# A change to a kernel

A Trainium2 kernel in raw Bass. Each change is traced through the code before it is run; then its result is given, and at the end why.

## The inputs

From the reference program:

~~~python
D_MODEL = 1024
BATCH = 1
SEQ = 256
DEPTH = 2
N_MIXERS = 2
HEAD_DIM = 64
N_HEADS = D_MODEL // HEAD_DIM
ATTN_WIDTH = N_HEADS * HEAD_DIM
ROPE_THETA = 10000.0
NORM_EPS = 1e-6
NSA_KV_HEADS = 2
NSA_GROUP = N_HEADS // NSA_KV_HEADS
NSA_KV_WIDTH = NSA_KV_HEADS * HEAD_DIM
NSA_BRANCHES = 3
CMP_LEN = 32
CMP_STRIDE = 16
CMP_HIDDEN = 256
SLC_LEN = 64
SLC_TOP = 16
WIN_LEN = 512
NSA_IN = ATTN_WIDTH + 6 * NSA_KV_WIDTH + ATTN_WIDTH + NSA_BRANCHES * N_HEADS
SLC_Q_BLOCK = 32
WIN_Q_BLOCK = 128
DIL_PATTERNS = ((128, 1), (512, 4), (2048, 16))
DIL_GROUP_HEADS = (N_HEADS - 2 * (N_HEADS // 3), N_HEADS // 3, N_HEADS // 3)
DIL_IN = 4 * ATTN_WIDTH
DIL_Q_BLOCK = 32
CHUNK = 64
Q_BLOCK = 128
NEG_INF = -1e30
LN_EPS = 1e-5
RMS_EPS = 1e-6
MLA_HEADS = 8
MLA_Q_RANK = 384
MLA_KV_RANK = 256
MLA_NOPE = 64
MLA_ROPE = 32
MLA_V = 64
SWA_HEADS = 8
SWA_KV_HEADS = 2
SWA_WINDOW = 128
SWA_LEFT_CHUNKS = SWA_WINDOW // CHUNK
FOX_HEADS = 8
CK_HEADS = 8
CK_LEFT_CHUNKS = 8
def setup_inputs(seed=0):
    out = dict(first_inputs(seed))
    for name, value in second_inputs(seed + 1).items():
        if name != "x":
            out[name + "_2"] = value
    return out
def setup_inputs(seed=0):
    import zlib
    import numpy as np
    out = dict(_drawn_inputs(seed))
    spreads = {}
    factors = {'norm_g': 4.83,
     'ada_b': 4.11,
     'nsa_pe_k': 8.0,
     'nsa_pe_v': 8.0,
     'nsa_ck_w1': 3.87,
     'nsa_ck_w2': 3.81,
     'ab_q_norm_2': 8.0,
     'ab_kv_norm_2': 8.0,
     'ab_sinks_2': 8.0,
     'cd_rel_bias_2': 7.991}
    for name, (base, spread) in spreads.items():
        noise = np.random.default_rng([zlib.crc32(name.encode()), seed]).standard_normal(out[name].shape)
        drawn = base * np.exp(spread * noise) if base else spread * noise
        out[name] = jnp.asarray(drawn.astype(out[name].dtype))
    for name, factor in factors.items():
        out[name] = (out[name] * factor).astype(out[name].dtype)
    return out
~~~

## The kernel

This version passes the check below. Parts that the changes do not touch are left out, as marked.

~~~python
from contextlib import ExitStack
import numpy as np
import concourse.bass as bass
from concourse import mybir
P = 128
D = 1024
T = 256
NT = T // P
KT = D // P
H = 16
DH = 64
HALF = DH // 2
SLOTS = 2
SLOT = 3072
ADA_C, ADA_W = 8, 384
ADA_EARLY = 6
ADA_PE = 4
NSA_C, NSA_W = 8, 358
DIL_C, DIL_W = 16, 256
AB_C, AB_W = 4, 360
# ... lines 21 to 27 stand in the diff
EPS_RMS = 1e-6
EPS_LN = 1e-5
ALPHA = 4.0 ** 0.25
SCALE = DH ** -0.5
# ... lines 32 to 48 left out
class Tally:
    def __init__(self, eng, own):
        self.eng, self.own, self.n, self.turns = eng, own, {}, None
    def mark(self, ins, sem):
        ins.then_inc(sem, 1)
        self.n[sem.name] = self.n.get(sem.name, 0) + 1
    def done(self, ins, sem=None):
        sem = self.own if sem is None else sem
# ... lines 57 to 72 left out
    shape = list(a.shape)
    shape[axis] = n
    return a.broadcast_to(shape)
def two_stacks(nc, a, out):
    with ExitStack() as ctx:
        def sem(name):
            return ctx.enter_context(nc.semaphore(name))
# ... lines 80 to 83 left out
        def sb(name, shape, dt=F32, over=None, skip=0):
# ... lines 85 to 93 left out
        tok = sb("tok", [P, NT, D])
# ... lines 95 to 107 left out
        acc = sb("acc", [P, 2, ADA_W], over="probT")
# ... lines 109 to 114 left out
        mod0 = sb("mod0", [P, 3 * D])
# ... lines 116 to 143 left out
        G = [ctx.enter_context(nc.psum_tensor(f"G{i}", [P, 512], F32)) for i in range(4)]
        S = [ctx.enter_context(nc.psum_tensor(f"S{i}", [P, 512], F32)) for i in range(2)]
        TB = [ctx.enter_context(nc.psum_tensor(f"T{i}", [P, 512], F32)) for i in range(2)]
# ... lines 147 to 161 left out
        blkT = u[:, 1, 2864:2864 + 960].rearrange("p (v c g n) -> p v c g n", v=2, c=16, g=2)
# ... lines 163 to 166 left out
        landed = [sem(f"slot{i}_landed") for i in range(SLOTS)]
        hi_done, lo_done = sem("hi_done"), sem("lo_done")
        used = sem("used")
        x_loaded, tab_loaded, small_loaded = sem("x_loaded"), sem("tab_loaded"), sem("small_loaded")
        ident_loaded = sem("ident_loaded")
        c_loaded, c_ready, cb_ready = sem("c_loaded"), sem("c_ready"), sem("cb_ready")
        mod0_loaded, mod1_loaded, swa_loaded, ck_loaded = (sem(n) for n in ("mod0_loaded", "mod1_loaded", "swa_loaded", "ck_loaded"))
        vec_loaded, vec_used = [sem("vec0_loaded"), sem("vec1_loaded")], sem("vec_used")
        consts_set, stored = sem("consts_set"), sem("stored")
        mod1_used, swa_used = sem("mod1_used"), sem("swa_used")
        dve_step, act_step, pool_step = sem("dve_step"), sem("act_step"), sem("pool_step")
        early_landed = [sem(f"early{m}_landed") for m in range(ADA_EARLY)]
        early, late = stage("ada_early", "summed full taken"), stage("ada_late", "begun summed full taken")
        norm = stage("norm", "var rstd ready")
        turn = stage("turn", "turned taken low")
        out_ready = sem("out_ready")
        proj = {n: stage(n, "full taken") for n in ("nsa_in", "dil_in", "ab_in", "uq", "ukv", "cd_in")}
        outp = stage("outp", "full taken")
        ffn = [stage(f"ffn{i}", "gu_hi gu_lo dn_hi dn_lo gu_full silu_done hidden high act_ready") for i in range(2)]
        att = stage("att", "scores maxes probs turns turned pv outs")
        nsa_s = stage("nsa", "pos_turned pos_taken cmp_sub cmp_summed kc_ready blocks hidden hidden_act hid_turned hid_taken hid8 kv_full kcT_ready vbd scored cmp_exp cmp_prob cmp_turned cmp_taken cmp_out rot_ready keys_ready gates_exp silu")
        dil_s = stage("dil", "rot_ready lse_in lse_out silu")
        ab_s = stage("ab", "c_ready nope rot_ready")
        cd_s = stage("cd", "f_in f_exp f_ln f_ready cum aug_ready flipped bias_ready")
# ... lines 191 to 209 stand in the diff
            return ring[:, n % SLOTS, 0:cols]
        def tiles_of(n, k, w):
            return slot_of(n, k * w).rearrange("p (k w) -> p k w", k=k)
        def wait_landed(eng, n, more=0):
            eng.wait_ge(landed[n % SLOTS], more * 16 + 16 * (n // SLOTS + 1))
        def norm_ready(i):
            return 2 * (i + 1 if i < 3 else i - 1)
        block = ctx.enter_context(nc.Block())
        group_of = {}
        for name, n0 in first.items():
# ... lines 220 to 294 stand in the diff
            pe.wait_ge(late["summed"], c + 1)
            if c > 0:
                pe.wait_ge(late["taken"], c)
            pe.matmul(bank[:, 0:ADA_W], ones[:], late_parts(c), start=True, stop=True).then_inc(late["full"], 1)
# ... lines 299 to 301 left out
        def plan_turn(name, groups, split=False):
# ... lines 303 to 306 left out
        def turned_all(name):
            groups, _, t0, l0, split = turns[name]
            return (turn["low"], l0 + len(groups)) if split else (turn["taken"], t0 + sum(len(takes) for _, takes in groups))
        def turned_tile(name, t):
            _, _, _, l0, _ = turns[name]
# ... lines 312 to 314 left out
        def turn_src(g, take):
            rows, cols, dst, n = take
            return TB[g % 2][rows[0]:rows[1], cols[0]:cols[1]].rearrange("p (n c) -> p n c", n=n)[:, :, P - dst.shape[2]:]
        def turn_pe(pe, name, ready=None, tile=None):
            groups, _, t0, l0, split = turns[name]
            for g, (srcs, takes) in of_tile(groups, tile):
# ... lines 321 to 324 left out
                for n, (src, width) in enumerate(srcs):
                    ins = pe.transpose(TB[g % 2][0:width, n * P:(n + 1) * P], src, ident)
# ... lines 327 to 333 left out
        def turn_low(dve, name, tile=None):
            groups, _, t0, _, _ = turns[name]
            for g, (srcs, takes) in of_tile(groups, tile):
                dve.wait_ge(turn["taken"], t0 + g + 1)
                rows, cols, dst, n = takes[0]
                low = dst_low[name][g]
                dve.tensor_tensor(low, turn_src(g, takes[0]), dst.bitcast(F32), ALU.subtract).then_inc(turn["low"], 1)
        def rotate(tl, dst, src, c, s, n, half, t, scratch, ready=None):
# ... lines 342 to 352 left out
        def rows_to(dst, src, per=4, width=P, t_n=NT):
# ... lines 354 to 367 left out
        def att_pe(pe, name, between=None):
            jobs, b0 = att_jobs[name], att_base[name]
            n = len(jobs)
            for i in range(n + 3):
                if i < n:
                    q, k, _, _ = jobs[i]
                    if i >= 2:
                        pe.wait_ge(att["maxes"], 2 * (b0 + i - 1))
                    pe.matmul(S[i % 2][:, 0:P], q[:, 0:P], k[:, 0:P], start=True, stop=True)
                    pe.matmul(S[i % 2][:, P:SW], q[:, P:T], k[:, 0:T], start=True, stop=True).then_inc(att["scores"], 1)
                    if between is not None:
                        between(i)
                if 2 <= i < n + 2:
                    j = i - 2
                    pe.wait_ge(att["probs"], 2 * (b0 + j) + 2)
                    if j >= 2:
                        pe.wait_ge(att["turned"], b0 + j - 1)
                    for b in range(3):
                        ins = pe.transpose(TB[j % 2][:, b * P:(b + 1) * P], prob[:, j % 3, 1 + b * P:1 + (b + 1) * P], ident)
                    ins.then_inc(att["turns"], 1)
                if i >= 3:
                    j = i - 3
                    v = jobs[j][2]
                    pe.wait_ge(att["turned"], b0 + j + 1)
                    if j >= 3:
                        pe.wait_ge(att["outs"], b0 + j - 2)
                    o = G[j % 3]
                    pt = probT[:, j % 3, :]
                    pe.matmul(o[:, 0:P], pt[:, 0:P], v[0], start=True, stop=True)
                    pe.matmul(o[:, P:2 * P], pt[:, P:2 * P], v[0], start=True, stop=False)
                    pe.matmul(o[:, P:2 * P], pt[:, 2 * P:SW], v[1], start=False, stop=True).then_inc(att["pv"], 1)
        def att_dve(dve, tl, name, bias_of, scale_of, take, sink=None, between=None):
# ... lines 400 to 478 left out
        qaug = tok[:, :, 0:8 * FOXW]
        kaug = rotk[:, :, 0:8 * FOXW]
        cd_rot = (rows_to(qT, blocks_of(qaug, FOXW), width=FOXW) + rows_to(kT, blocks_of(kaug, FOXW), width=FOXW)
                  + rows_to(q2T, blocks_of(u[:, :, 1544:2056])) + rows_to(q2T[:, 4:8, :], blocks_of(u[:, :, 2056:2568])))
        for name, groups in (("h0", turn_full), ("nsa_kc", nsa_kc), ("nsa_plain", nsa_plain), ("nsa_rot", nsa_rot), ("o0", turn_full),
                             ("h1", turn_full), ("dil_rot", dil_rot), ("o1", turn_full), ("x0", turn_resid), ("ab_c", ab_c),
# ... lines 485 to 490 stand in the diff
            pool.memset(ones[:], 1.0).then_inc(consts_set, 1)
            pool.memset(kc2[:], 0.0).then_inc(consts_set, 1)
            pool.wait_ge(consts_set, 3)
            tl = Tally(pool, pool_step)
            def load_vec(v):
                if v >= 2:
                    pool.wait_ge(vec_used, v - 1)
                pool.dma_start(vec[:, v % 2, :], a["vecs"][v:v + 1, :].rearrange("a d -> (a d)").partition_broadcast(P)).then_inc(vec_loaded[v % 2], 16)
            def rstd_of(i):
                for t in range(NT):
                    pool.wait_ge(norm["var"], 2 * i + t + 1)
                    pool.tensor_tensor(rstd[:, t:t + 1], var[:, t:t + 1], mhalf[:, t:t + 1], ALU.pow).then_inc(norm["rstd"], 1)
            def rotate_all(dst, lo, scratch, ready):
                for t in range(NT):
                    rotate(tl, dst[:, t, :].rearrange("p (h d) -> p h d", h=H), u[:, t, lo:lo + D].rearrange("p (h d) -> p h d", h=H),
                           cos, sin, H, HALF, t, scratch, ready)
            load_vec(0)
            rstd_of(0)
            load_vec(1)
            load_vec(2)
            for dst, src in ((mod1[:], a["ada_b"][1:2, :]), (mod0[:, ADA_EARLY * ADA_W:], a["ada_b"][0:1, ADA_EARLY * ADA_W:])):
# ... lines 512 to 522 stand in the diff
                for k in range(LATE_DVE, KT):
                    tl.done(pool.tensor_tensor(late_term, w[:, k, :], csil[:, k:k + 1].broadcast_to([P, ADA_W]), ALU.mult))
                    tl.done(pool.tensor_tensor(part, part, late_term, ALU.add), late["summed"] if k == KT - 1 else None)
            rstd_of(1)
            for dst, lo in ((tok, 0), (rotk, D)):
                pool.wait_ge(proj["dil_in"]["taken"], 2 * ((lo + D) // DIL_W))
# ... lines 529 to 542 left out
            for lo, base in ((0, P), (P, 0), (2 * P, P)):
                pool.dma_start(b8[:, :, lo:lo + P], bass.AP(tensor=rev.tensor, offset=base, ap=[[1, P], [rev.shape[1], 8], [1, P]])).then_inc(ck_loaded, 16)
# ... lines 545 to 552 left out
        def _(pe):
# ... lines 554 to 557 left out
            def gemm_chunk(name, st, m, j, w, n_k=KT, before_tile=None):
# ... lines 559 to 561 left out
                for t in range(NT):
                    if before_tile is not None:
                        before_tile(t)
                    for k in range(n_k):
                        ins = split_products(G[(j % 2) * 2 + t][:, 0:w], hTh[:, k, t * P:(t + 1) * P], hTl[:, k, t * P:(t + 1) * P],
# ... lines 567 to 598 left out
            def ffn_pe(name, st):
                def gate_up(b, s):
                    pe.wait_ge(st["gu_lo"], s + 1)
                    for part in range(2):
                        bank = S[b][:, part * T:(part + 1) * T]
                        for k in range(KT):
# ... lines 605 to 607 left out
                            ins = pe.matmul(bank, wlo[b][:, at], hTh[:, k, :], start=False, stop=(k == KT - 1))
                    ins.then_inc(st["gu_full"], 1)
                def down(b, s, start, stop):
                    pe.wait_ge(st["dn_lo"], s + 1)
                    pe.wait_ge(st["act_ready"], s + 1)
                    for t in range(NT):
                        for half in range(2):
                            at = slice(2 * KT * P + half * 512, 2 * KT * P + (half + 1) * 512)
                            ts = slice(t * P, (t + 1) * P)
                            ins = split_products(G[2 * t + half][:], acth[:, b, ts], actl[:, b, ts], whi[b][:, at], wlo[b][:, at], start, stop)
# ... lines 618 to 621 left out
                with pe.Fori(0, (FF_STEPS - 2) // 2) as i:
                    for j in range(2):
                        s = i * 2 + (1 + j)
                        pe.wait_ge(st["hidden"], s)
# ... lines 626 to 628 left out
            def norm_tiles(i, per_tile=2):
                def ready(g):
                    if g % per_tile == 0:
                        pe.wait_ge(norm["ready"], norm_ready(i) - 1 + g // per_tile)
# ... lines 633 to 635 left out
            for m in range(ADA_EARLY):
                if m >= 2:
                    pe.wait_ge(early["taken"], m - 1)
                bank = S[m % 2][:, 0:ADA_W]
                pe.wait_ge(early_landed[m], 16)
# ... lines 641 to 643 left out
                pe.wait_ge(early["summed"], m + 1)
                pe.matmul(bank, ones[:], acc[:, m % 2, :], start=False, stop=True).then_inc(early["full"], 1)
            pe.wait_ge(ident_loaded, 16)
            st = proj["nsa_in"]
            for m in range(NSA_C):
# ... lines 649 to 656 stand in the diff
                        ins = pe.transpose(TB[0][:, v * 16:(v + 1) * 16], pe_rows[:, v, :], ident[0:16, 0:16])
                    ins.then_inc(nsa_s["pos_turned"], 1)
# ... lines 659 to 672 stand in the diff
            turn_pe(pe, "nsa_plain")
            pe.wait_ge(nsa_s["hidden_act"], 2)
            for v in range(2):
                for mh in range(2):
                    at = (2 * v + mh) * 2 * NCMP
                    ins = pe.transpose(G[3][:, at:at + 2 * NCMP], hidr[:, v, mh * P:(mh + 1) * P], ident[0:2 * NCMP, 0:2 * NCMP])
            ins.then_inc(nsa_s["hid_turned"], 1)
            pe.wait_ge(nsa_s["hid_taken"], 1)
            for mh in range(2):
                ins = pe.matmul(S[0][:, 0:2 * NCMP], w2[:, mh, 0:P], hid[:, 0, mh, :], start=(mh == 0), stop=(mh == 1))
            ins.then_inc(nsa_s["kv_full"], 1)
            pe.wait_ge(*turned_all("nsa_plain"))
            pe.wait_ge(nsa_s["kcT_ready"], 4)
            for t in range(NT):
                for pr in range(H // 2):
                    ins = pe.matmul(G[2 * t + pr // 4][:, (pr % 4) * P:(pr % 4 + 1) * P], q2T[:, pr, t * P:(t + 1) * P],
                                    kc2[:, pr // 4, :], start=True, stop=True)
            ins.then_inc(nsa_s["scored"], 1)
            pe.wait_ge(nsa_s["hid8"], 4)
            for g in range(2):
                for mh in range(2):
                    ins = pe.matmul(S[1][0:8 * NCMP, g * DH:(g + 1) * DH], hid8[:, g, mh, :], w2[:, mh, P:3 * DH],
                                    start=(mh == 0), stop=(mh == 1))
            ins.then_inc(nsa_s["kv_full"], 1)
# ... lines 697 to 699 left out
            pe.wait_ge(*turned_all("nsa_rot"))
            pe.wait_ge(nsa_s["cmp_prob"], 1)
            for b in range(4):
                ins = pe.transpose(TB[0][0:8 * NCMP, b * P:(b + 1) * P], sc[:, b * 8:(b + 1) * 8, :], ident)
            ins.then_inc(nsa_s["cmp_turned"], 1)
            pe.wait_ge(nsa_s["cmp_taken"], 1)
            pe.wait_ge(nsa_s["vbd"], 2)
# ... lines 707 to 719 stand in the diff
            project_out(1, "dil_out")
            gemm("ab_in", proj["ab_in"], AB_C, AB_W, 0, "x0", norm_tiles(2))
            pe.wait_ge(ab_s["c_ready"], 1)
            turn_pe(pe, "ab_c")
            pe.wait_ge(*turned_all("ab_c"))
            pe.wait_ge(proj["ab_in"]["taken"], 2 * AB_C)
            wide("uq", proj["uq"], 0, 3, 384)
            pe.wait_ge(proj["uq"]["taken"], 4)
            wide("ukv", proj["ukv"], 3, 2, 512)
            pe.wait_ge(ab_s["rot_ready"], 1)
            pe.wait_ge(ab_s["nope"], 4)
            pe.wait_ge(proj["ukv"]["taken"], 4)
            turn_pe(pe, "ab_rot")
            pe.wait_ge(*turned_all("ab_rot"))
# ... lines 734 to 736 left out
            pe.wait_ge(*turned_all("f0"))
            ffn_pe("ffn0", ffn[0])
            gemm("cd_in", proj["cd_in"], CD_C, CD_W, 0, "x1", norm_tiles(6))
            pe.wait_ge(proj["cd_in"]["taken"], 2 * CD_C)
            pe.wait_ge(ck_loaded, 48)
            for h in range(8):
                if h >= 4:
                    pe.wait_ge(cd_s["bias_ready"], h - 3)
                pe.matmul(G[h % 4][:, 0:SW], table("flip"), bias8[:, h * SW:(h + 1) * SW], start=True, stop=True).then_inc(cd_s["flipped"], 1)
# ... lines 746 to 749 left out
            pe.matmul(S[0][:, 8:16], ones[:], f[:, 0:8], start=False, stop=True).then_inc(cd_s["cum"], 1)
            pe.wait_ge(cd_s["aug_ready"], 1)
            pe.wait_ge(proj["cd_in"]["taken"], 2 * CD_C)
            turn_pe(pe, "cd_rot")
            pe.wait_ge(*turned_all("cd_rot"))
# ... lines 755 to 757 left out
            pe.wait_ge(*turned_all("f1"))
            ffn_pe("ffn1", ffn[1])
        @block.scalar
        def _(sc_e):
            tl = Tally(sc_e, act_step)
            sc_e.dma_start(csil, a["c"]).then_inc(c_loaded, 16)
# ... lines 764 to 776 stand in the diff
                sc_e.copy(whi[(k0 + j) % 2][:, 0:cols], raw).then_inc(hi_done, 1)
            def take_chunk(name, st, q, j, w):
                at = q * (2 * w) + j * w
                for t in range(NT):
                    if t == 0:
                        sc_e.wait_ge(st["full"], q * 2 + j + 1)
                    else:
                        sc_e.wait_ge(used, q * 2 + (split0[name] + j + 1))
                    dst = u[:, t, at:at + w] if isinstance(at, int) else u[:, t, bass.ds(at, w)]
                    sc_e.copy(dst, G[j * 2 + t][:, 0:w]).then_inc(st["taken"], 1)
# ... lines 787 to 820 left out
            def ffn_act(name, turn_name, st):
                n0, k0 = first[name], split0[name]
# ... lines 823 to 833 left out
                def silu(q, b):
                    sc_e.wait_ge(st["gu_full"], q * 2 + b + 1)
                    sc_e.activation(sil[:, b, :], S[b][:, 0:T], ACT.Silu).then_inc(st["silu_done"], 1)
                def high_act(q, b):
                    sc_e.wait_ge(st["hidden"], q * 2 + b + 1)
                    sc_e.copy(acth[:, b, :], act[:, b, :]).then_inc(st["high"], 1)
# ... lines 840 to 852 left out
                    silu(q, 0)
                    high_act(q, 0)
                    high_dn(q, 1)
# ... lines 856 to 862 stand in the diff
                sc_e.wait_ge(nsa_s["hidden"], 2 * v + 2)
                sc_e.activation(hidr[:, v, :], S[v][0:2 * NCMP, 0:256], ACT.Silu).then_inc(nsa_s["hidden_act"], 1)
            sc_e.wait_ge(early["full"], ADA_EARLY)
            nsa_high(0)
            sc_e.dma_start(tab[:, P:], a["tables"][:, P:]).then_inc(tab_loaded, 16)
            for dst, src in ((q_gain, a["q_norm"]), (kv_gain, a["kv_norm"]), (sinks, a["sinks"]), (forget, a["b_forget"])):
                sc_e.dma_start(dst, src.partition_broadcast(P)).then_inc(small_loaded, 16)
# ... lines 870 to 937 left out
            sc_e.activation(fox[:, 1, :], fox[:, 1, :], ACT.Ln, bias=1.0).then_inc(cd_s["f_ln"], 1)
# ... lines 939 to 944 left out
        def _(dve):
            tl = Tally(dve, dve_step)
            done = tl.done
            TT, STT, TS = dve.tensor_tensor, dve.scalar_tensor_tensor, dve.tensor_scalar
            def note(signal):
                done(dve.tensor_copy(scm[:, 0:1], mv[:, 0, 0:1]), signal)
            def ada_sum(raw, m):
                w = raw[:, 0:KT * ADA_W].rearrange("p (k w) -> p k w", k=KT)
                part = acc[:, m % 2, :]
                done(TS(part, w[:, ADA_PE, :], csil[:, ADA_PE:ADA_PE + 1], None, ALU.mult))
                for k in range(ADA_PE + 1, KT):
                    done(STT(part, w[:, k, :], csil[:, k:k + 1], part, ALU.mult, ALU.add), early["summed"] if k == KT - 1 else None)
            def ada_take(m):
# ... lines 958 to 965 stand in the diff
            def moments(src, t, pieces, layer_norm, eps):
                for c, piece in enumerate(src):
                    done(dve.bn_stats(bstat[:, t, c, :], piece))
                done(dve.bn_aggr(mv[:, t, :], bstat[:, t, 0:pieces, :]))
                v, mean = var[:, t:t + 1], mv[:, t, 0:1]
                if layer_norm:
                    done(TS(v, mv[:, t, 1:2], eps, None, ALU.add), norm["var"])
# ... lines 973 to 984 left out
            def ada_norm(i, mod, t):
                done(TT(tok[:, t, :], x[:, t, :], mod[:, D:2 * D], ALU.mult))
                dve.wait_ge(norm["rstd"], 2 * i + t + 1)
                done(STT(tok[:, t, :], tok[:, t, :], rstd[:, t:t + 1], mod[:, 0:D], ALU.mult, ALU.add), norm["ready"])
            def layer_norm(i, g, b, pieces, t):
                moments([], t, pieces, True, EPS_LN)
                done(STT(x[:, t, :], x[:, t, :], mv[:, t, 0:1], g, ALU.subtract, ALU.mult))
                dve.wait_ge(norm["rstd"], 2 * i + t + 1)
# ... lines 993 to 997 left out
            def project_out(i, name, gatev, between, finish, turn_name):
                turn_low(dve, f"o{i}")
                low(name, 0, 1, KT * OUT_W)
                for m in range(OUT_C):
                    for t in range(NT):
# ... lines 1003 to 1006 left out
                        cols = slice(m * OUT_W, (m + 1) * OUT_W)
                        y, part = G[(m % 2) * 2 + t][:, 0:OUT_W], x[:, t, cols]
# ... lines 1009 to 1026 left out
            def ffn_dve(i, name, turn_name):
# ... lines 1028 to 1031 left out
                def hidden(q, b):
# ... lines 1033 to 1045 left out
            def ffn_out(name, finish, turn_name=None):
                dve.wait_ge(used, split0[name] + FF_STEPS)
                for t in range(NT):
                    for half in range(2):
                        part = x[:, t, half * 512:(half + 1) * 512]
# ... lines 1051 to 1064 left out
            for m in range(ADA_EARLY):
                dve.wait_ge(early_landed[m], 16)
                ada_sum(early_raw[m], m)
                if m == 1:
                    dve.wait_ge(x_loaded, 16)
                    for t in range(NT):
                        moments([x[:, t, c * 512:(c + 1) * 512] for c in range(2)], t, 2, False, EPS_RMS)
                    dve.wait_ge(mod0_loaded, 16)
                if m >= 1:
                    ada_take(m - 1)
            ada_take(ADA_EARLY - 1)
            scale_gain(mod0)
# ... lines 1077 to 1115 stand in the diff
                kd = kdup[:, t, :].rearrange("p (n two d) -> p n two d", n=4, two=2)
                for lo, n in ((256, 0), (512, 2)):
                    rotate(tl, kd[:, n:n + 2, 0, :], u[:, t, lo:lo + P].rearrange("p (g d) -> p g d", g=2), cos, sin, 2, HALF, t, flat)
                done(dve.tensor_copy(kd[:, :, 1, :], kd[:, :, 0, :]), nsa_s["keys_ready"])
            nsa_low(5)
            dve.wait_ge(*turned_all("nsa_kc"))
            for v in range(2):
                for g in range(2):
                    for far in range(2):
                        src = a2[:, v, g, 16 * far:16 * far + 240].rearrange("p (n b two) -> p b n two", two=2, b=8)[:, :, :, 0]
                        done(TT(blkT[:, v, far * 8:far * 8 + 8, g, :], src, over(peT[:, v, far * 8:far * 8 + 8], 2, NCMP), ALU.add), nsa_s["blocks"])
            nsa_low(6)
# ... lines 1128 to 1135 stand in the diff
                    rows = slice(odd * DH, (odd + 1) * DH)
                    done(dve.tensor_copy(kc2[rows, g, odd * NCMP:(odd + 1) * NCMP], S[0][rows, g * NCMP:(g + 1) * NCMP]), nsa_s["kcT_ready"])
            dve.wait_ge(nsa_s["rot_ready"], NT)
            for g in range(2):
                for mh in range(2):
                    done(dve.tensor_copy(hid8[:, g, mh, :].rearrange("p (r n) -> p r n", r=8),
                                         over(hid[:, 1, mh, g * NCMP:(g + 1) * NCMP], 1, 8)), nsa_s["hid8"])
# ... lines 1143 to 1156 left out
            for t in range(NT):
                part = sc[:, t * H:(t + 1) * H, :]
# ... lines 1159 to 1167 left out
            dve.wait_ge(*turned_all("nsa_rot"))
# ... lines 1169 to 1173 left out
            def add_gated(j, o, r):
                h, branch = j % H, 1 + j // H
                done(TT(r, r, gates[:, :, h, branch], ALU.mult))
                for t in range(NT):
                    dst = tok[:, t, h * DH:(h + 1) * DH]
                    ins = STT(dst, o[:, t, :], r[:, t:t + 1], dst, ALU.mult, ALU.add)
# ... lines 1180 to 1193 stand in the diff
            gate_out(u[:, :, 1792:2816])
            low("nsa_out", 0, 0, KT * OUT_W)
            def norm_1(t):
                moments([], t, 4, False, EPS_RMS)
                ada_norm(1, mod1, t)
            project_out(0, "nsa_out", mod0[:, 2 * D:3 * D], lambda: low("dil_in", 0, 0, KT * DIL_W), norm_1, "h1")
            turn_low(dve, "h1", 1)
            low("dil_in", 0, 1, KT * DIL_W)
# ... lines 1202 to 1207 stand in the diff
            group = [g for g, n in enumerate(groups) for _ in range(n)]
            dve.wait_ge(*turned_all("dil_rot"))
            top, share = glse[:, 6, 0:NT], glse[:, 5, 0:6].rearrange("p (t g) -> p t g", t=NT)
# ... lines 1211 to 1246 left out
            for i, (lo, w, gain) in enumerate(latents):
                for t in range(NT):
                    moments([u[:, t, lo:lo + w]], t, 1, False, EPS_RMS)
                for t in range(NT):
                    dve.wait_ge(norm["rstd"], 2 * (3 + i) + t + 1)
                    ins = STT(tok[:, t, lo:lo + w], u[:, t, lo:lo + w], rstd[:, t:t + 1], gain, ALU.mult, ALU.mult)
# ... lines 1253 to 1378 left out
        "ada_w0": tiles(v["ada_w"][0], ADA_W), "ada_w1": tiles(v["ada_w"][1], ADA_W), "ada_b": v["ada_b"],
        "nsa_w_in": tiles(np.concatenate([v["nsa_w_in"][0][:, D:D + NSA_Q], v["nsa_w_in"][0][:, 0:D], v["nsa_w_in"][0][:, D + NSA_Q:]], axis=1), NSA_W),
# ... lines 1381 to 1384 left out
        "nsa_w_out": tiles(v["nsa_w_out"][0], OUT_W),
        "dil_w_in": tiles(v["dil_w_in"][0], DIL_W), "dil_w_out": tiles(v["dil_w_out"][0], OUT_W),
        "ab_w_in": tiles(v["ab_w_in_2"][0], AB_W), "ab_w_uq": tiles(v["ab_w_uq_2"][0], 768),
        "ab_w_ukv": tiles(v["ab_w_ukv_2"][0], 1024), "ab_w_out": tiles(v["ab_w_out_2"][0], OUT_W),
        "cd_w_in": tiles(v["cd_w_in_2"][0], CD_W), "cd_w_out": tiles(v["cd_w_out_2"][0], OUT_W),
        "ffn0": ffn_steps(v["ffn_w_gate_2"][0], v["ffn_w_up_2"][0], v["ffn_w_down_2"][0]),
        "ffn1": ffn_steps(v["ffn_w_gate_2"][1], v["ffn_w_up_2"][1], v["ffn_w_down_2"][1]),
# ... lines 1392 to 1404 left out
~~~

## The check

Each version is built for the chip and then run in the instruction-level simulator with its race detector on. The run must end, and the outputs must be finite and agree with the reference within bounds. A version can fail by a data race, a semaphore race, a deadlock, NaN or inf, wrong values, a read of memory that it has not written, or a refusal by the build. The simulator fills memory that was never written with NaN and refuses most reads of bytes that still belong to an earlier tile. The race detector takes semaphore waits and drains, with what follows from them, as order. Queue order serves between TensorE's matmuls and transposes, except in the row-tile case below; on another engine it does not order a compute instruction's write after an earlier compute instruction's read, whatever the distance. It also counts as data races, when nothing orders them, two engines on one PSUM bank and 32-partition quadrant, reads included; two matmuls from different row tiles of one tiling mode into one bank and quadrant; and two Pool instructions in which different Q7 cores both read or both write the same 16 partitions, the cores being counted from each operand's start partition. A wait on an engine's compute instruction covers its earlier compute instructions. Most reads of SBUF or PSUM bytes last written under another tensor's name are refused, padding included.

## Change 1, to the kernel above

~~~diff
--- before.py
+++ after.py
@@ -21,7 +21,7 @@
 CD_C, CD_W = 10, 308
 OUT_C, OUT_W = 4, 256
 LATE = 2 * ADA_C - ADA_EARLY
-LATE_FIRST = 3
+LATE_NSA = 8
 NSA_Q = 768
 FF_STEPS = 22
 NCMP = 15
@@ -191,19 +191,20 @@
         first, n_items = {}, 0
         split0, part0 = {}, {}
         n_split = n_part = 0
-        for name, count in (("nsa_in", NSA_C), ("w1", 4), ("late", LATE), ("nsa_out", OUT_C),
-                            ("dil_in", DIL_C), ("dil_out", OUT_C), ("ab_in", AB_C), ("uq", 1), ("ukv", 1),
+        for name, count in (("nsa_in", NSA_C), ("w1", 2), ("late", LATE_NSA), ("nsa_out", OUT_C),
+                            ("dil_in", DIL_C), ("late_gate", LATE - LATE_NSA), ("dil_out", OUT_C), ("ab_in", AB_C), ("uq", 1), ("ukv", 1),
                             ("ab_out", OUT_C), ("ffn0", FF_STEPS), ("cd_in", CD_C), ("cd_out", OUT_C), ("ffn1", FF_STEPS)):
             first[name] = n_items
             n_items += count
-            if name not in ("late", "w1"):
+            if name not in ("w1", "late", "late_gate"):
                 split0[name] = n_split
                 n_split += count
                 if not name.startswith("ffn"):
                     part0[name] = n_part
                     n_part += count
-        head = ("nsa nsa late nsa late nsa late nsa w1 nsa w1 nsa w1 nsa w1" + " late" * (LATE - LATE_FIRST)).split()
-        nsa_item, w1_item, late_item = ([n for n, kind in enumerate(head) if kind == what] for what in ("nsa", "w1", "late"))
+        late_item = [first["late"] + c for c in range(LATE_NSA)] + [first["late_gate"] + c for c in range(LATE - LATE_NSA)]
+        w1_early = [u[:, :, 1792:2816].rearrange("p t (k w) -> p t k w", k=4), tok[:].rearrange("p t (k w) -> p t k w", k=4)]
+        w1_early_landed = [sem("w1_0_landed"), sem("w1_1_landed")]
         early_raw = [ring[:, 0, :], ring[:, 1, :]] + [sb(f"early{i}", [P, SLOT], over=o, skip=s)[:]
                                                       for i, (o, s) in enumerate((("whi0", 0), ("wlo0", 0), ("qT", 0), ("qT", 4 * SLOT)))]
         def slot_of(n, cols):
@@ -220,75 +221,25 @@
             for n in range(n0, n_items):
                 group_of[n] = name
         def released(n):
-            if n in nsa_item:
-                return lo_done, nsa_item.index(n) + 1
-            if n in w1_item:
-                return nsa_s["hidden"], w1_item.index(n) + 1
             if n in late_item:
                 return late["summed"], late_item.index(n) + 1
             name = group_of[n]
             m = n - first[name]
+            if name == "w1":
+                return nsa_s["hidden"], m + 3
             if name.startswith("ffn"):
                 return ffn[int(name[3:])]["dn_lo"], m + 1
             return lo_done, part0[name] + m + 1
-        @block.sync
-        def _(sp):
-            def fetch(n, src, cols):
-                sp.wait_ge(*(released(n - SLOTS) if n >= SLOTS else (early["full"], n + 1)))
-                sp.dma_start(slot_of(n, cols), src).then_inc(landed[n % SLOTS], 16)
-            def group(name, srcs, cols):
-                n0, count = first[name], srcs.shape[0]
-                for j in range(min(SLOTS, count)):
-                    fetch(n0 + j, srcs[j], cols)
-                if count > 2 * SLOTS:
-                    with sp.Fori(1, count // SLOTS) as i:
-                        for j in range(SLOTS):
-                            done, value = released(n0 + j)
-                            sp.wait_ge(done, i * SLOTS + (value - SLOTS))
-                            sp.dma_start(slot_of(n0 + j, cols), srcs[i * SLOTS + j]).then_inc(landed[(n0 + j) % SLOTS], 16)
-                else:
-                    for j in range(SLOTS, count):
-                        fetch(n0 + j, srcs[j], cols)
-            for m in range(ADA_EARLY):
-                sp.dma_start(early_raw[m][:, 0:KT * ADA_W], a["ada_w0"][m]).then_inc(early_landed[m], 16)
-                if m == 1:
-                    sp.dma_start(x[:], a["x"].rearrange("b (t p) d -> p (b t) d", p=P)).then_inc(x_loaded, 16)
-                if m == 2:
-                    bias = a["ada_b"][0:1, 0:ADA_EARLY * ADA_W].rearrange("a d -> (a d)")
-                    sp.dma_start(mod0[:, 0:ADA_EARLY * ADA_W], bias.partition_broadcast(P)).then_inc(mod0_loaded, 16)
-            for n in range(len(head)):
-                if n in nsa_item:
-                    fetch(n, a["nsa_w_in"][nsa_item.index(n)], KT * NSA_W)
-                elif n in w1_item:
-                    fetch(n, a["cmp_w1"][w1_item.index(n)], 2048)
-                else:
-                    c = late_item.index(n)
-                    fetch(n, a["ada_w0"][ADA_EARLY + c] if c < LATE - ADA_C else a["ada_w1"][c - (LATE - ADA_C)], KT * ADA_W)
-            group("nsa_out", a["nsa_w_out"], KT * OUT_W)
-            group("dil_in", a["dil_w_in"], KT * DIL_W)
-            group("dil_out", a["dil_w_out"], KT * OUT_W)
-            group("ab_in", a["ab_w_in"], KT * AB_W)
-            group("uq", a["ab_w_uq"], 3 * 768)
-            group("ukv", a["ab_w_ukv"], 2 * 1024)
-            group("ab_out", a["ab_w_out"], KT * OUT_W)
-            group("ffn0", a["ffn0"], 3072)
-            group("cd_in", a["cd_w_in"], KT * CD_W)
-            group("cd_out", a["cd_w_out"], KT * OUT_W)
-            group("ffn1", a["ffn1"], 3072)
-            for t in range(NT):
-                sp.wait_ge(norm["ready"], norm_ready(8) - 1 + t)
-                sp.dma_start(out[:, t * P:(t + 1) * P, :].rearrange("b p d -> p (b d)"), x[:, t, :]).then_inc(stored, 16)
-            sp.wait_ge(stored, 16 * NT)
         LATE_BANK, LATE_DVE, LATE_BUFS = 3, 3, 5
         late_acc = [u[:, b // 3, 2864 + (b % 3) * ADA_W:2864 + (b % 3 + 1) * ADA_W] for b in range(LATE_BUFS + 1)]
         late_term = late_acc.pop()
         late_dst = ([mod0[:, m * ADA_W:(m + 1) * ADA_W] for m in range(ADA_EARLY, ADA_C)]
                     + [mod1[:, m * ADA_W:(m + 1) * ADA_W] for m in range(ADA_C)])
         def late_round(i, step, lag):
-            c = LATE_FIRST + (i - lag) // step
-            return c if i >= lag and (i - lag) % step == 0 and c < LATE else None
+            c = (i - lag) // step
+            return c if i >= lag and (i - lag) % step == 0 and c < LATE_NSA else None
         def late_parts(c):
-            return late_acc[(c - LATE_FIRST) % LATE_BUFS] if c >= LATE_FIRST else acc[:, c % 2, :]
+            return late_acc[c % LATE_BUFS] if c < LATE_NSA else acc[:, c % 2, :]
         def late_sum(pe, c, bank):
             if c is None:
                 return
@@ -485,6 +436,63 @@
                              ("ab_rot", ab_rot), ("o2", turn_full), ("f0", turn_resid), ("x1", turn_resid), ("cd_rot", cd_rot),
                              ("o3", turn_full), ("f1", turn_resid)):
             plan_turn(name, groups, name in dst_low)
+        @block.sync
+        def _(sp):
+            def fetch(n, src, cols):
+                sp.wait_ge(*(released(n - SLOTS) if n >= SLOTS else (early["full"], n + 1)))
+                sp.dma_start(slot_of(n, cols), src).then_inc(landed[n % SLOTS], 16)
+            def group(name, srcs, cols):
+                n0, count = first[name], srcs.shape[0]
+                for j in range(min(SLOTS, count)):
+                    fetch(n0 + j, srcs[j], cols)
+                if count > 2 * SLOTS:
+                    with sp.Fori(1, count // SLOTS) as i:
+                        for j in range(SLOTS):
+                            done, value = released(n0 + j)
+                            sp.wait_ge(done, i * SLOTS + (value - SLOTS))
+                            sp.dma_start(slot_of(n0 + j, cols), srcs[i * SLOTS + j]).then_inc(landed[(n0 + j) % SLOTS], 16)
+                else:
+                    for j in range(SLOTS, count):
+                        fetch(n0 + j, srcs[j], cols)
+            for m in range(ADA_EARLY):
+                sp.dma_start(early_raw[m][:, 0:KT * ADA_W], a["ada_w0"][m]).then_inc(early_landed[m], 16)
+                if m == 1:
+                    sp.dma_start(x[:], a["x"].rearrange("b (t p) d -> p (b t) d", p=P)).then_inc(x_loaded, 16)
+                if m == 2:
+                    bias = a["ada_b"][0:1, 0:ADA_EARLY * ADA_W].rearrange("a d -> (a d)")
+                    sp.dma_start(mod0[:, 0:ADA_EARLY * ADA_W], bias.partition_broadcast(P)).then_inc(mod0_loaded, 16)
+            def fetch_w1(i):
+                sp.dma_start(w1_early[i], a["cmp_w1"][i].rearrange("p (t k w) -> p t k w", t=2, k=4)).then_inc(w1_early_landed[i], 16)
+            for n in range(NSA_C):
+                fetch(n, a["nsa_w_in"][n], KT * NSA_W)
+                if n == 1:
+                    fetch_w1(0)
+                if n == 3:
+                    sp.wait_ge(*turned_all("h0"))
+                    fetch_w1(1)
+            for i in range(2):
+                fetch(first["w1"] + i, a["cmp_w1"][2 + i], 2048)
+            def fetch_late(c):
+                fetch(late_item[c], a["ada_w0"][ADA_EARLY + c] if c < LATE - ADA_C else a["ada_w1"][c - (LATE - ADA_C)], KT * ADA_W)
+            for c in range(LATE_NSA):
+                fetch_late(c)
+            group("nsa_out", a["nsa_w_out"], KT * OUT_W)
+            group("dil_in", a["dil_w_in"], KT * DIL_W)
+            for c in range(LATE_NSA, LATE):
+                fetch_late(c)
+            group("dil_out", a["dil_w_out"], KT * OUT_W)
+            group("ab_in", a["ab_w_in"], KT * AB_W)
+            group("uq", a["ab_w_uq"], 3 * 768)
+            group("ukv", a["ab_w_ukv"], 2 * 1024)
+            group("ab_out", a["ab_w_out"], KT * OUT_W)
+            group("ffn0", a["ffn0"], 3072)
+            group("cd_in", a["cd_w_in"], KT * CD_W)
+            group("cd_out", a["cd_w_out"], KT * OUT_W)
+            group("ffn1", a["ffn1"], 3072)
+            for t in range(NT):
+                sp.wait_ge(norm["ready"], norm_ready(8) - 1 + t)
+                sp.dma_start(out[:, t * P:(t + 1) * P, :].rearrange("b p d -> p (b d)"), x[:, t, :]).then_inc(stored, 16)
+            sp.wait_ge(stored, 16 * NT)
         @block.gpsimd
         def _(pool):
             pool.memset(mhalf[:], -0.5).then_inc(consts_set, 1)
@@ -512,11 +520,11 @@
                 pool.dma_start(dst, src.rearrange("a d -> (a d)").partition_broadcast(P)).then_inc(mod1_loaded, 16)
             pool.wait_ge(tab_loaded, 16)
             pool.wait_ge(proj["nsa_in"]["taken"], 2 * -(-(NSA_Q + D) // NSA_W))
+            pool.wait_ge(nsa_s["hidden"], 2)
             pool.wait_ge(nsa_s["keys_ready"], NT)
             rotate_all(tok, NSA_Q, flat, nsa_s["rot_ready"])
-            tl.n[late["summed"].name] = LATE_FIRST
-            for c in range(LATE_FIRST, LATE):
-                pool.wait_ge(late["begun"], c - LATE_FIRST + 1)
+            for c in range(LATE_NSA):
+                pool.wait_ge(late["begun"], c + 1)
                 n = late_item[c]
                 wait_landed(pool, n)
                 w, part = tiles_of(n, KT, ADA_W), late_parts(c)
@@ -649,8 +657,6 @@
                 if m >= 2:
                     pe.wait_ge(st["taken"], 2 * (m - 1))
                 gemm_chunk("nsa_in", st, m, m, NSA_W, before_tile=turn_first("nsa_in", "h0", norm_tiles(0)) if m == 0 else None)
-                if 1 <= m <= LATE_FIRST:
-                    late_sum(pe, m - 1, S[(m - 1) % 2])
                 if m == 3:
                     pe.wait_ge(small_loaded, 16 * SMALL_LOADS)
                     for v in range(2):
@@ -659,14 +665,16 @@
                     pe.wait_ge(nsa_s["kc_ready"], 1)
                     pe.wait_ge(nsa_s["pos_taken"], 1)
                     turn_pe(pe, "nsa_kc")
-                if m >= 4:
+                for i in {4: (0,), 5: (1,), 7: (2, 3)}.get(m, ()):
                     pe.wait_ge(nsa_s["blocks"], 8)
-                    v, kh = (m - 4) // 2, m % 2
-                    n = w1_item[m - 4]
-                    wait_landed(pe, n)
-                    w1 = tiles_of(n, 8, 256)
+                    v, kh = i // 2, i % 2
+                    if i < 2:
+                        pe.wait_ge(w1_early_landed[i], 16)
+                    else:
+                        wait_landed(pe, first["w1"] + i - 2)
                     for c in range(8):
-                        ins = pe.matmul(S[v][0:2 * NCMP, 0:256], blkT[:, v, kh * 8 + c, :, :], w1[:, c, :],
+                        w1 = w1_early[i][:, c // 4, c % 4, :] if i < 2 else tiles_of(first["w1"] + i - 2, 8, 256)[:, c, :]
+                        ins = pe.matmul(S[v][0:2 * NCMP, 0:256], blkT[:, v, kh * 8 + c, :, :], w1,
                                         start=(kh == 0 and c == 0), stop=(kh == 1 and c == 7))
                     ins.then_inc(nsa_s["hidden"], 1)
             pe.wait_ge(st["taken"], 2 * NSA_C)
@@ -707,13 +715,15 @@
             for b in range(4):
                 pe.matmul(G[b][:], pcT[:, b, :], vbd[:, b % 2, :], start=True, stop=True).then_inc(nsa_s["cmp_out"], 1)
             pe.wait_ge(nsa_s["cmp_summed"], 4)
-            att_pe(pe, "nsa", lambda i: late_sum(pe, late_round(i, 4, 4), G[LATE_BANK]))
+            att_pe(pe, "nsa", lambda i: late_sum(pe, late_round(i, 4, 1), G[LATE_BANK]))
             def project_out(i, name):
                 gemm(name, outp, OUT_C, OUT_W, i * 2 * OUT_C, f"o{i}",
                      lambda g: pe.wait_ge(out_ready, 2 * i + g // 2 + 1) if g % 2 == 0 else None)
             project_out(0, "nsa_out")
             gemm("dil_in", proj["dil_in"], DIL_C, DIL_W, 0, "h1", norm_tiles(1))
             pe.wait_ge(proj["dil_in"]["taken"], 2 * DIL_C)
+            for c in range(LATE_NSA, LATE):
+                late_sum(pe, c, S[c % 2])
             turn_pe(pe, "dil_rot", lambda g: pe.wait_ge(dil_s["rot_ready"], g // 2 + 1))
             pe.wait_ge(*turned_all("dil_rot"))
             att_pe(pe, "dil")
@@ -764,13 +774,10 @@
             sc_e.dma_start(ident, a["tables"][:, 0:P]).then_inc(ident_loaded, 16)
             sc_e.wait_ge(c_loaded, 16)
             tl.done(sc_e.activation(csil, csil, ACT.Silu), c_ready)
-            def high(name, q, j, cols, n=None):
+            def high(name, q, j, cols):
                 n0, k0 = first[name], split0[name]
-                if n is None:
-                    n = n0 + j
-                    sc_e.wait_ge(landed[n % 2], q * 16 + 16 * (n // 2 + 1))
-                else:
-                    wait_landed(sc_e, n)
+                n = n0 + j
+                sc_e.wait_ge(landed[n % 2], q * 16 + 16 * (n // 2 + 1))
                 if not isinstance(q, int) or k0 + 2 * q + j >= 2:
                     sc_e.wait_ge(used, q * 2 + (k0 + j - 1))
                 raw = ring[:, n % 2, 0:cols]
@@ -856,7 +863,7 @@
                 silu(FF_STEPS // 2 - 1, 1)
                 high_act(FF_STEPS // 2 - 1, 1)
             def nsa_high(m):
-                high("nsa_in", m // 2, m % 2, KT * NSA_W, nsa_item[m])
+                high("nsa_in", m // 2, m % 2, KT * NSA_W)
             def nsa_take(m):
                 take_chunk("nsa_in", proj["nsa_in"], m // 2, m % 2, NSA_W)
             def hidden_act(v):
@@ -958,8 +965,8 @@
                 dve.wait_ge(early["full"], m + 1)
                 dst = mod0[:, m * ADA_W:(m + 1) * ADA_W]
                 done(TT(dst, dst, S[m % 2][:, 0:ADA_W], ALU.add), early["taken"])
-            def low(name, q, j, cols, n=None):
-                n, k = first[name] + j if n is None else n, split0[name] + j
+            def low(name, q, j, cols):
+                n, k = first[name] + j, split0[name] + j
                 dve.wait_ge(hi_done, q * 2 + (part0[name] + j + 1))
                 raw = ring[:, n % 2, 0:cols]
                 TT(wlo[k % 2][:, 0:cols], raw, whi[k % 2][:, 0:cols].bitcast(F32), ALU.subtract).then_inc(lo_done, 1)
@@ -1077,39 +1084,32 @@
             def late_begin(c):
                 n = late_item[c]
                 wait_landed(dve, n)
-                if c >= LATE_FIRST + LATE_BUFS:
+                if c >= LATE_BUFS:
                     dve.wait_ge(late["full"], c - LATE_BUFS + 1)
-                w, part, blocks = tiles_of(n, KT, ADA_W), late_parts(c), KT if c < LATE_FIRST else LATE_DVE
+                w, part, blocks = tiles_of(n, KT, ADA_W), late_parts(c), KT if c >= LATE_NSA else LATE_DVE
                 done(TS(part, w[:, 0, :], csil[:, 0:1], None, ALU.mult))
                 for k in range(1, blocks):
                     done(STT(part, w[:, k, :], csil[:, k:k + 1], part, ALU.mult, ALU.add),
-                         None if k < blocks - 1 else late["summed" if c < LATE_FIRST else "begun"])
+                         None if k < blocks - 1 else late["summed" if c >= LATE_NSA else "begun"])
             def late_take(c, bank):
                 dve.wait_ge(late["full"], c + 1)
                 done(TT(late_dst[c], late_dst[c], bank[:, 0:ADA_W], ALU.add), late["taken"])
             def nsa_low(m):
-                low("nsa_in", m // 2, m % 2, KT * NSA_W, nsa_item[m])
+                low("nsa_in", m // 2, m % 2, KT * NSA_W)
             ada_norm(0, mod0, 0)
             nsa_low(0)
             turn_low(dve, "h0", 0)
             ada_norm(0, mod0, 1)
             turn_low(dve, "h0", 1)
             nsa_low(1)
-            late_begin(0)
             nsa_low(2)
-            dve.wait_ge(mod1_loaded, 32)
-            for c in range(1, LATE_FIRST):
-                late_take(c - 1, S[(c - 1) % 2])
-                if c == 2:
-                    nsa_low(3)
-                late_begin(c)
+            nsa_low(3)
             dve.wait_ge(proj["nsa_in"]["taken"], 2 * 3)
             for t in range(NT):
                 ins = dve.tensor_copy(kcdup[:, t, :].rearrange("p (n two d) -> p n two d", n=4, two=2),
                                       over(u[:, t, 0:256].rearrange("p (n d) -> p n d", n=4), 2, 2))
                 done(ins, nsa_s["kc_ready"] if t == 1 else None)
             nsa_low(4)
-            late_take(LATE_FIRST - 1, S[(LATE_FIRST - 1) % 2])
             dve.wait_ge(tab_loaded, 16)
             dve.wait_ge(small_loaded, 16 * SMALL_LOADS)
             for t in range(NT):
@@ -1128,8 +1128,8 @@
             nsa_low(7)
             done(TS(negsink[:], sinks, -1.0, None, ALU.mult))
             dve.wait_ge(nsa_s["hidden"], 4)
-            late_begin(LATE_FIRST)
-            late_begin(LATE_FIRST + 1)
+            late_begin(0)
+            late_begin(1)
             dve.wait_ge(nsa_s["kv_full"], 1)
             for g in range(2):
                 for odd in range(2):
@@ -1180,14 +1180,15 @@
                     tl.mark(ins, tl.own if t == 0 else att["outs"])
             def late_steps(i):
                 c = late_round(i, 5, 2)
-                if c is not None and c + 3 < LATE:
+                if c is not None and c + 3 < LATE_NSA:
                     late_begin(c + 3)
-                c = late_round(i - 1, 4, 4)
+                c = late_round(i - 1, 4, 1)
                 if c is not None:
                     late_take(c, G[LATE_BANK])
-                if c == LATE - 1:
+                if c == LATE_NSA - 1:
                     scale_gain(mod1)
-            late_begin(LATE_FIRST + 2)
+            dve.wait_ge(mod1_loaded, 32)
+            late_begin(2)
             attention("nsa", lambda i: table("causal"), add_gated, between=late_steps)
             dve.wait_ge(att["outs"], att_base["nsa"] + 2 * H)
             dve.wait_ge(nsa_s["silu"], 1)
@@ -1202,6 +1203,11 @@
             with dve.Fori(1, DIL_C // 2) as i:
                 for j in range(2):
                     low("dil_in", i, j, KT * DIL_W)
+            tl.n[late["summed"].name] = LATE_NSA
+            for c in range(LATE_NSA, LATE):
+                late_begin(c)
+            for c in range(LATE_NSA, LATE):
+                late_take(c, S[c % 2])
             low("dil_out", 0, 0, KT * OUT_W)
             groups = (6, 5, 5)
             offs = (0, 6, 11, 16)
~~~

### Trace

1. Hunks in order.
- `LATE_FIRST = 3` becomes `LATE_NSA = 8`.
- Items: `w1` 2, `late` 8, new `late_gate` 2 after `dil_in`. `w1_early` is views of `u` 1792:2816 and of `tok`, with two semaphores.
- `released` is rewritten. The sync block moves below the `plan_turn` calls.
- `late_round` and `late_parts` are re-based. Chunks 8 and 9 use `acc`.
- Pool adds `hidden` >= 2 and sums chunks 0..7.
- PE drops three early `late_sum` calls, spreads hidden work over m = 4, 5, 7, uses lag 1 on `G[3]`, and adds `late_sum` for 8 and 9 on `S[c % 2]` before `dil_rot`.
- ACT and DVE `high`/`low` lose `n`.
- DVE late calls move; 8 and 9 come after the `dil_in` lows.

2. Ring numbers. `nsa_in` is 0..7, `w1` 8..9, `late` 10..17, `nsa_out` 18..21, `dil_in` 22..37, `late_gate` 38..39, `dil_out` 40..43. For chunk m, `high` waits landed 16*(m//2+1) on slot m%2, which matches item m. Fetch 8 waits lo_done 7; fetch 10 waits hidden 3; fetch 18 waits summed 7; fetch 38 waits the `lo_done` of item 36; fetch 40 waits summed 9. Each names the last user of its slot. Closed.

3. Does `w1_early[0]` collide with projection output in `u`? Chunk 5 writes columns 1790..2147, the first to overlap. ACT copies it after `full` for chunk 5, and PE runs hidden i=0 after chunk 4, before that gemm. The wait covers the earlier matmul. `w1_early[0]` is fetched before chunk 5 exists and read after `w1_early_landed[0]` >= 16. Closed.

4. Does `w1_early[1]` overwrite `tok` still being transposed? SP waits `turned_all("h0")`, after the transposes that read `tok`. The next printed writer is Pool's `rotate_all(tok, ...)`, behind `hidden` >= 2, which is the i=1 matmul. Could that SP wait block? DVE gets through `turn_low(dve, "h0", 1)` needing only chunks 0 and 1, so no. What else overlays `tok` is left out.

5. Hidden steps. i=0 and 1 go to `S[0]`, i=2 and 3 to `S[1]`, at m=7. Item 9 needs lo_done 8, which gemm 7 itself needs, so no cycle arises. `blocks` 8 follows `ada_take(5)` on DVE, so the early banks have been read.

6. Late rounds in the NSA attention. PE: i = 1, 5, ..., 29 gives c = 0..7. DVE takes at i = 2, 6, ..., 30. Begins: c+3 = 3..7 at i = 2, 7, 12, 17, 22. `late_begin(7)` waits full 3, given at PE i=9, and PE needs summed 8 at i=29. DVE takes chunk 1 at i=6 and PE needs taken 2 at i=9. No deadlock. At i=1 `G[3]` is written with no `maxes` wait before it; the guard is `cmp_summed` 4, placed after four `cmp_out` products. The lines that raise it are left out; its count and place fit the bank reads.

7. Modulation coverage. Chunks 0 and 1 finish `mod0`, and chunks 2..7 fill `mod1` 0:2304, past the 2048 columns of shift and scale. Chunks 8 and 9 fill 2304:3072, needed only by the dilated output gate. `mod1_loaded` 32 is waited before the first take. Values hold.

8. Counters for chunks 8 and 9. Pool raises `summed` to 8; DVE sets `tl.n[late["summed"].name] = LATE_NSA` and raises 9 and 10. The DVE increments come after `late_take(7)`, whose `full` 8 followed PE's wait on summed 8. These increments are ordered. `acc` overlays `probT`, whose NSA reads end before DVE passes its `att["outs"]` wait; it is then written by DVE before PE reads it.

9. Banks for chunks 8 and 9. PE runs:
   - c=8: wait summed 9, taken 8, matmul into `S[0]`, full 9.
   - c=9: wait summed 10, taken 9, matmul into `S[1]`, full 10.
   DVE runs `late_begin(8)`, `late_begin(9)`, `late_take(8, S[0])`, `late_take(9, S[1])`. `S[0]` is read before PE passes taken 9. Who orders the read of `S[1]` with its next writer? That read raises taken to 10.

10. The PE instructions following are `turn_pe(pe, "dil_rot", ...)`, which waits Pool's `rot_ready`, then `pe.wait_ge(*turned_all("dil_rot"))`, then `att_pe(pe, "dil")`. In `att_pe`, `if i >= 2: pe.wait_ge(att["maxes"], ...)` skips i = 0 and 1, so job 1 writes `S[1][:, 0:P]` and `S[1][:, P:SW]` with no wait on DVE. No printed PE line waits for taken 10.

11. Could an indirect chain supply it? If DVE made the `dil_rot` copies, yes. After `late_take(9)` its printed lines are `low("dil_out", 0, 0, ...)`, some constants, and `dve.wait_ge(*turned_all("dil_rot"))`: it waits for those copies as a consumer and makes none. Pool's `rot_ready` follows `dil_in` `taken`, raised by ACT. Through SP, the first two `dil_out` fetches wait summed 9 and 10, both raised by `late_begin`, before the take. `dil_out` low 0 comes after the take, yet the printed PE path does not consume it before the attention. No link contains the `S[1]` read.

12. The accesses are a VectorE read of `S[1][:, 0:384]` and a TensorE write over the same bank and all quadrants. The Trainium skill's PSUM page says such overlap is not arbitrated and must be guarded by semaphores per bank and quadrant. The delay from the `dil_rot` transposes is timing, not order. The removed early rounds were followed by the `blocks` wait, which covered this hazard; the new place has none.

13. Weighing: rings, counts and early weight buffers close, and no cycle was found. The unordered `S[1]` read against job 1 of the dilated attention stands on every schedule as a missing order. The forecast is a data race on that PSUM bank; the remaining doubt is a hidden ACT wait on a later DVE step.

Verdict before the run: it fails with a data race (chance of passing: 12 in 100).

### Result

The version failed with a data race.

~~~text
PsumBankConflict: PSUM bank conflict (core 0): PE WRITE(S1) and the earlier DVE READ(S1) both use PSUM bank 5, partitions 0-31, and nothing orders them: the earlier instruction is DVE instruction #497 and engine PE is only synchronized with DVE instructions through #496.
Prior Instruction I-6830 : DVE TensorTensor wait:S[ada_late_full]>=10 out=[dt.float32@bias8_74_set+2688:[[3072, 128], [1, 384]]] in=[dt.float32@bias8_74_set+2688:[[3072, 128], [1, 384]], dt.float32@S1_set:[[512, 128], [1, 384]]] op=AluOpType.add  update:S[ada_late_taken]++1
Current Instruction I-2203 :  PE Matmult out=[dt.float32@S1_set:[[512, 128], [1, 128]]] in=[dt.float32@kT_55_set+131072:[[2048, 64], [1, 128]], dt.float32@qT_54_set+131072:[[2048, 64], [1, 128]]] start_tensor_calc=True stop_tensor_calc=True tile_size=(64, 128) tile_position=(64, 0) 
~~~

## Trying a fix

Steps 9 to 12 found this fault: DVE instruction #497 is late_take(9, S[1]), which raises ada_late_taken to 10, and the PE write is job 1 of the dilated attention. PE needs a wait for taken 10 just before att_pe(pe, "dil"), the first later writer of S[1].

~~~diff
--- before.py
+++ after.py
@@ -727,4 +727,5 @@
             turn_pe(pe, "dil_rot", lambda g: pe.wait_ge(dil_s["rot_ready"], g // 2 + 1))
             pe.wait_ge(*turned_all("dil_rot"))
+            pe.wait_ge(late["taken"], LATE)
             att_pe(pe, "dil")
             project_out(1, "dil_out")
~~~

LATE is 10, the count that the last late_take gives, so both bank reads precede the dilated jobs. That take needs full 10, which PE raises before the new wait, and no printed DVE line between them needs a dilated score, so no cycle arises. The remaining risk is a second race that the first hid, such as one over acc and probT in the dilated attention; the waits on turns and full seem to cover it. Chance of passing: 85 in 100.

The patched version passed the check.

The run confirms that a wait for taken 10 before `att_pe(pe, "dil")` closes the race and brings no deadlock; the patched version was not run on a chip. The patch cures the fault and keeps the whole change. It gives up the overlap of job 0, which writes `S[0]`, with the take of chunk 9; a wait between jobs 0 and 1, through `between(0)`, would keep it, but that form was not run.

## Why change 1 failed

The deciding rule, that every engine pair on a PSUM bank and quadrant needs an order, is in the check's text and the Trainium skill's PSUM page. Before the change, the takes from the S banks came ahead of the `blocks` signals for which PE waited.

The hazard is real on a chip too: that page reports errors and wrong data for such overlap, and a late read would take scores into `mod1`. The `dil_rot` transposes stand between the two on PE and may keep them apart in time, but nothing makes them do so; this was not run on a chip.

The trace in hindsight. The forecast was right, by the right cause. Steps 9 to 11 decided it, and they hold. Step 6 rested on left-out lines for what raises `cmp_summed`, and step 4 for what else overlays `tok`; the patched version, which differs by one line, passed the check with both unchanged. The doubt in step 13, a hidden ACT wait that would supply the order, is settled: none orders this pair.

To carry over. When a PSUM bank round moves to just before a pipeline whose first jobs skip their bank wait, check that the next write to each bank is ordered after the bank's last read, by a direct wait or by a chain of waits, since a per-round wait covers only the rounds before the last.
